# A change to a kernel

A Trainium2 kernel in Tile. Each change is traced through the code before it is run; then its result is given, and at the end why.

## The inputs

From the reference program:

~~~python
D_MODEL = 1024
BATCH = 1
SEQ = 512
DEPTH = 2
DEC_BATCH = 8
DEC_SEQ = 8
PAST_LEN = 2048
PAGE_SIZE = 128
N_META = 16
D_FF = 2816
SSD_HEADS = 8
SSD_HEAD_DIM = 64
SSD_INNER = SSD_HEADS * SSD_HEAD_DIM
SSD_GROUPS = 2
SSD_STATE = 64
SSD_CONV = 4
SSD_CONV_DIM = SSD_INNER + 2 * SSD_GROUPS * SSD_STATE
CHUNK = 128
SB_HEADS = 8
SB_HEAD_DIM = 64
SB_WIDTH = SB_HEADS * SB_HEAD_DIM
BLOCK_Q = 128
D_MIX = SSD_INNER + SB_WIDTH
IN_COLS = SSD_INNER + SSD_CONV_DIM + SSD_HEADS + 3 * SB_WIDTH
EPS = 1e-6
kernel_name = 'hymba_ssd_stickbreaking_macaron_step'
~~~

The reference program's inputs, by name, type and shape:

~~~text
x_prompt: float32 [1, 512, 1024]
x_sample: float32 [8, 8, 1024]
cache_k: float32 [2, 160, 128, 8, 64]
cache_v: float32 [2, 160, 128, 8, 64]
state_ssm: float32 [2, 8, 8, 64, 64]
state_conv: float32 [2, 8, 3, 768]
page_table: int32 [8, 16]
meta_tokens: float32 [16, 1024]
norm_ffn1: float32 [2, 1024]
ffn1_w_gu: float32 [2, 1024, 5632]
ffn1_w_down: float32 [2, 2816, 1024]
norm_mix: float32 [2, 1024]
w_in: float32 [2, 1024, 2824]
conv_w: float32 [2, 4, 768]
conv_b: float32 [2, 768]
dt_bias: float32 [2, 8]
A_log: float32 [2, 8]
D_skip: float32 [2, 8]
ssd_norm: float32 [2, 512]
q_norm: float32 [2, 64]
k_norm: float32 [2, 64]
sb_bias: float32 [2, 8]
sb_out_norm: float32 [2, 512]
w_out: float32 [2, 1024, 1024]
norm_ffn2: float32 [2, 1024]
ffn2_w_gu: float32 [2, 1024, 5632]
ffn2_w_down: float32 [2, 2816, 1024]
~~~

## The kernel

This version passes the check below. Parts that the changes do not touch are left out, as marked.

~~~python
from contextlib import ExitStack
import numpy as np
import concourse.bass as bass
import concourse.tile as tile
from concourse import mybir
F32 = mybir.dt.float32
F32R = mybir.dt.float32r
BF16 = mybir.dt.bfloat16
I32 = mybir.dt.int32
AF = mybir.ActivationFunctionType
ALU = mybir.AluOpType
PSUM = bass.MemoryType.PSUM
# ... lines 13 to 16 left out
NTOK = 592
NPHYS = 160
BIG = -30000.0
CHUNKS = [(0, 16), (16, 128), (144, 128), (272, 128), (400, 128), (528, 64)]
def const_arrays():
    p = np.arange(128)
    f = np.float32
# ... lines 24 to 30 stand in the diff
        for m in range(4):
            for h in range(8):
                hb[32 * q + h, m] = (p // 64 + 2 * m == h)
    c["hb"] = hb
    bs = np.zeros((128, 128))
# ... lines 36 to 38 left out
    t8 = np.zeros((128, 64))
    o8 = np.zeros((128, 64))
    q64 = np.arange(64)
    same = q64[:, None] // 8 == q64[None, :] // 8
    t8[:64] = same & (q64[:, None] <= q64[None, :])
    o8[:64] = same
    c["tri8"] = t8
# ... lines 46 to 52 stand in the diff
    dsel = np.zeros((128, 8))
    for h in range(8):
        dsel[h, h] = 1.0
# ... lines 56 to 64 left out
    same = q64[:, None] // 8 == q64[None, :] // 8
# ... lines 66 to 85 left out
class Kern:
    def __init__(self, tc, ctx, I, O, CA, CM):
        self.tc, self.nc, self.I, self.O = tc, tc.nc, I, O
        self.CA, self.CM = CA, CM
        pool = lambda name, bufs, **kw: ctx.enter_context(tc.tile_pool(name=name, bufs=bufs, **kw))
        self.cp = pool("cp", 1)
        self.ap = pool("ap", 14)
        self.xp = pool("xp", 1)
# ... lines 94 to 100 stand in the diff
        self.pq = pool("pq", 1, space=PSUM)
        self.pm = pool("pm", 2, space=PSUM)
        self.dr = pool("dr", 1, space=DRAM)
    def cst(self, shape, name, dt=F32):
        return self.cp.tile(shape, dt, name=name)
    def act(self, name, shape=None, dt=F32):
        return self.ap.tile(shape or [128, NTOK], dt, name=name, tag="a")
    def tmp(self, name, shape=None, dt=F32):
        return self.tp.tile(shape or [128, 620], dt, name=name, tag="t")
    XTAGS = ["dec", "dec", "hx", "hx", "e2", "xd", "xe", "yt"]
# ... lines 111 to 117 stand in the diff
        return self.xp.tile(shape, F32, name=name, tag=tag, bufs=self.XTAGS.count(tag))
    def xtiles(self):
        self.X = [self.xp.tile([128, NTOK], F32, name=f"x{k}", tag=t, bufs=self.XTAGS.count(t))
# ... lines 121 to 128 stand in the diff
        return self.pg.tile(shape or [128, 512], F32, name=name, tag="g")
    def pair(self, name):
        return [self.bank(f"{name}{h}") for h in range(2)]
    def own(self, tag, shape):
        return self.pq.tile(shape, F32, name=tag, tag=tag)
    def mis(self, shape, name="mis"):
        return self.pm.tile(shape, F32, name=name, tag="pm")
    def cols(self, c0, n):
        self.c0, self.n = c0, n
        self.c1 = c0 + 2 * n
    def hv(self, t):
        return t[:, self.c0:self.c1].rearrange("p (a n) -> p a n", a=2)
# ... lines 141 to 143 left out
    def times_r(self, ps, t, P=128):
# ... lines 145 to 147 left out
    def setup(self):
        nc, I = self.nc, self.I
# ... lines 150 to 155 left out
        self.ident = self.c_ident
# ... lines 157 to 167 left out
        self.eps = self.cst([128, 1], "eps")
        nc.vector.memset(self.eps, 1e-6)
        self.XH, self.XL = [None] * KD, [None] * KD
# ... lines 171 to 176 left out
        for nm, per in rows:
# ... lines 178 to 182 left out
        for nm in ("q_norm", "k_norm"):
# ... lines 184 to 201 left out
        self.hp = self.cst([128, 48], "hp")
        for i, nm in enumerate(("dt_bias", "A_log", "sb_bias")):
# ... lines 204 to 208 left out
        self.nb = self.cst([128, 16], "nb")
# ... lines 210 to 225 left out
        pt = I["page_table"]
        for g in range(16):
            nc.sync.dma_start(ptk[8 * g:8 * g + 8, :], pt[:, g].partition_broadcast(8))
        ptr = pt.rearrange("b (a x) -> x (b a)", x=4)
        for x in range(4):
            nc.sync.dma_start(ptv[32 * x:32 * x + 32, :], ptr[x].partition_broadcast(32))
        kf = self.cst([128, 8], "kf")
        vf = self.cst([128, 32], "vf")
        nc.vector.tensor_copy(kf, ptk)
        nc.vector.tensor_copy(vf, ptv)
# ... lines 236 to 255 stand in the diff
        self.Cbd = [self.cst([128, 2, 128], f"cbd{i}") for i in range(1)]
        for t in self.Cbd:
            nc.gpsimd.memset(t, 0.0)
        self.car = [self.cst([2, 4, 4, 8], f"car{i}") for i in range(2)]
        for t in self.car:
            nc.gpsimd.memset(t, 1.0)
        self.zero = self.cst([128, 1], "zero")
# ... lines 263 to 267 left out
    def load_x(self):
        nc, I = self.nc, self.I
        self.xtiles()
        src = [(I["meta_tokens"], 16, 0)]
        xp = I["x_prompt"][0]
# ... lines 273 to 311 left out
        self.XH[k], self.XL[k] = self.half("mh"), self.half("ml")
# ... lines 313 to 319 left out
        self.XH[k], self.XL[k] = self.half("xh"), self.half("xl")
# ... lines 321 to 330 left out
    def rsqrt(self, out, v):
# ... lines 332 to 336 left out
        nc.vector.scalar_tensor_tensor(out, v, 1.5, out, ALU.add, ALU.mult)
    def norm_end(self):
        nc = self.nc
        a, b = self.c0, self.c1
        ps = self.pair("nps")
# ... lines 342 to 348 stand in the diff
        self.rsqrt(R[:, a:b], rv[:, a:b])
        self.R = R
    def raw(self, src, r0, nk, c0, ncol):
        t = self.wp.tile([128, 4, 256], F32, name="raw", tag="raw")
        self.nc.sync.dma_start(t[:, 0:nk, 0:ncol],
                               src[r0:r0 + nk * 128, c0:c0 + ncol].rearrange("(k p) c -> p k c", p=128))
# ... lines 355 to 357 left out
        hi = self.wp.tile([128, 4, 128], F32R, name="whi", tag="whi")
# ... lines 359 to 371 left out
    def gemm(self, src, r0, nk, c0, XH, XL, done, wide=2):
        kcs = []
        k = 0
        while k < nk:
            n = min(4, nk - k)
            kcs.append((k, n))
            k += n
        raws = {}
        def part(k, n, m, ps):
            if k not in raws:
                raws[k] = self.raw(src, r0 + k * 128, n, c0, wide * 128)
            hi, lo = self.split(raws[k], n, m)
            self.mm3(ps, hi, lo, n, XH[k:], XL[k:], k == 0, k + n == nk)
        for m in range(wide):
            ps = self.pair("g")
            for k, n in kcs:
                part(k, n, m, ps)
            done(m, ps)
    def ffn(self, wgu, wdn, after):
        nc = self.nc
        a, b = self.c0, self.c1
        R = self.R
        XH, XL = list(self.XH), list(self.XL)
# ... lines 395 to 422 left out
    def mixer(self, l):
        nc, I, O = self.nc, self.I, self.O
        win = I["w_in"][l]
        R = self.R
        XH, XL = list(self.XH), list(self.XL)
        spill = self.dr.tile([KD, 128, NTOK], F32, name=f"spill{l}")
        for k in range(KD):
            nc.sync.dma_start(spill[k], self.X[k])
        self.l = l
        q = self.headed(win, 1288, "q_norm", "q")
        self.past_prepare(q)
# ... lines 434 to 448 stand in the diff
        if l == 1:
            self.cols(16, 288)
        self.mix_ssd()
        self.mix_sb(OT)
# ... lines 453 to 457 left out
        for half in range(2):
            for mp in range(4):
                def odone(mi, ps):
                    m = 2 * mp + mi
                    x = self.X[m]
                    for p, v in self.each(ps, x):
                        nc.vector.tensor_tensor(v, p, v, ALU.add)
                    if half:
                        self.norm_tile(m, "norm_ffn2", l)
                self.gemm(wo, half * 512, 4, mp * 256, MH[4 * half:], ML[4 * half:], odone)
        self.norm_end()
# ... lines 469 to 491 stand in the diff
            ps = self.pair("hb")
            for h in range(2):
                nc.tensor.matmul(ps[h][:, 0:self.n], self.c_hb[32 * h:32 * h + 32, m * 128:(m + 1) * 128],
                                 r[32 * h:32 * h + 32, 0:self.n], start=True, stop=True)
            for p, v2 in self.each(ps, T[m]):
                nc.vector.scalar_tensor_tensor(v2, v2, g, p, ALU.mult, ALU.mult)
# ... lines 498 to 504 stand in the diff
    def kv_dst(self, nm, b):
        if b < 5:
            n = 128 if b < 4 else 16
            return self.O[nm + "_prompt"][self.l, 0, b * 128:b * 128 + n].rearrange("t h d -> t (h d)"), b * 128, n
        return self.O[nm + "_sample"][self.l].rearrange("b t h d -> (b t) (h d)"), 528, 64
# ... lines 510 to 515 left out
    def values(self, win):
        nc, R = self.nc, self.R
        vt = []
        def done(m, ps):
# ... lines 520 to 524 left out
        self.V = []
# ... lines 526 to 531 left out
    def conv(self, win):
        nc, R, l, I, O = self.nc, self.R, self.l, self.I, self.O
        cs = self.small("cs", [128, 6, 24], bufs=1)
        sc = I["state_conv"][l].rearrange("b t c -> (b t) c")
        ps = self.mis([128, 6, 24], "csp")
        for h in range(2):
            t = self.tmp("cst", [24, 384])
            nc.sync.dma_start(t, sc[:, h * 384:(h + 1) * 384])
            for j in range(3):
                nc.tensor.transpose(ps[:, 3 * h + j, :], t[:, j * 128:(j + 1) * 128], self.ident[0:24, 0:24])
        nc.vector.tensor_copy(cs, ps)
        co = self.small("co", [128, 6, 27], bufs=1)
        self.XC = []
# ... lines 545 to 559 stand in the diff
            for t in range(1, 4):
                nc.vector.scalar_tensor_tensor(acc[:, 0:616], u[:, t:t + 616], w[t], acc[:, 0:616], ALU.mult, ALU.add)
            nc.scalar.activation(u[:, 0:616], acc[:, 0:616], AF.Sigmoid)
            xc = self.act("xc")
            nc.vector.tensor_tensor(xc[:, 0:528], acc[:, 0:528], u[:, 0:528], ALU.mult)
            av = acc[:, 531:619].rearrange("p (s c) -> p s c", c=11)[:, :, 0:8]
            uv = u[:, 531:619].rearrange("p (s c) -> p s c", c=11)[:, :, 0:8]
            nc.vector.tensor_tensor(xc[:, 528:592].rearrange("p (s c) -> p s c", c=8), av, uv, ALU.mult)
# ... lines 568 to 579 stand in the diff
        nc, R, l = self.nc, self.R, self.l
        rw = self.small("dtr", [128, 8, 8], bufs=1)
        nc.sync.dma_start(rw, win[:, 1280:1288].rearrange("(k p) c -> p k c", p=128))
# ... lines 583 to 589 stand in the diff
            wt.append(t)
        ps = self.pair("dtp")
        for k in range(KD):
            for i, x in enumerate((self.XH[k], self.XL[k])):
                for h in range(2):
                    nc.tensor.matmul(ps[h][:, 0:self.n], wt[k // 4][:, k % 4, :], self.hv(x)[:, h, :],
# ... lines 596 to 598 left out
        pt = self.mis([128, 6, 8], "dtt")
        nc.vector.memset(pt, 0.0)
        for c, (t0, L) in enumerate(CHUNKS):
            nc.tensor.matmul(pt[0:L, c, :], df[0:64, t0:t0 + L], self.c_dsel[0:64, :], start=True, stop=True)
        sm = lambda n: self.small(n, [128, 6, 8], bufs=1)
        x, e, t, t2, p, self.dt, self.dA = (sm(n) for n in ("dx", "de", "dtn", "dt2", "dp", "dtv", "dA"))
# ... lines 605 to 607 left out
        nc.scalar.activation(e, e, AF.Exp, scale=-1.0)
# ... lines 609 to 618 left out
        nc.vector.tensor_tensor(self.dA, self.dt, bc(self.nA[:, l * 8:l * 8 + 8]), ALU.mult)
    def scan(self):
        nc, l, I, O = self.nc, self.l, self.I, self.O
        hT = self.small("hT", [128, 256], bufs=1)
        for c, (t0, L) in enumerate(CHUNKS):
            self.chunk(c, t0, L, hT)
            if c == 4:
# ... lines 626 to 632 stand in the diff
                    for b in range(2):
                        nc.sync.dma_start(dst[a, :, b], ho[64 * a:64 * a + 64, b, :].rearrange("p (g n) -> p g n", g=2))
    def chunk(self, c, t0, L, hT):
        nc, l, I, O = self.nc, self.l, self.I, self.O
        XC = self.XC
        smp = c == 5
        tri = self.c_tri8[0:64, :] if smp else self.c_tri[0:L, 0:L]
# ... lines 640 to 651 stand in the diff
        nc.vector.tensor_tensor(te[0:L], pc[0:L, 8:16], csn[0:L], ALU.add)
        nc.scalar.activation(te[0:L], te[0:L], AF.Exp)
# ... lines 654 to 666 stand in the diff
        dec = []
        for g in range(2):
            pd = self.mis([128, 4, L], "pd")
            nc.tensor.matmul(pd[0:L], self.m_id[0:L, 0:L], msk.unsqueeze(1).to_broadcast([L, 4, L]), start=True, stop=False)
            for h in range(4):
                nc.tensor.matmul(pd[0:L, h, :], dA[:, 4 * g + h:4 * g + h + 1].to_broadcast([L, L]), tri,
                                 start=False, stop=(h == 3))
            d = self.ssd("dec", [128, 4, L])
            for h in range(4):
                nc.scalar.activation(d[0:L, h, :], pd[0:L, h, :], AF.Exp, bias=csn[0:L, 4 * g + h:4 * g + h + 1])
# ... lines 677 to 683 stand in the diff
            nc.vector.tensor_tensor(dec[g][0:L], dec[g][0:L], pS[0:L, g, :].unsqueeze(1).to_broadcast([L, 4, L]), ALU.mult)
        px = self.mis([128, 8, 64], "px")
        for j in range(4):
            nc.tensor.transpose(px[0:L, 2 * j:2 * j + 2, :].rearrange("p a d -> p (a d)"), XC[j][:, t0:t0 + L], self.ident)
        xd = self.ssd("xd", [128, 8, 64])
# ... lines 689 to 716 stand in the diff
                nc.tensor.matmul(pt2[64 * g:64 * g + 64, :], bt[0:L, 64 * g:64 * g + 64],
                                 xe[0:L, 4 * g:4 * g + 4, :].rearrange("p h d -> p (h d)"), start=True, stop=True)
            if c == 0:
                nc.vector.tensor_copy(hT, pt2)
            else:
                for g in range(2):
                    hg = hT[64 * g:64 * g + 64, :].rearrange("p (h d) -> p h d", h=4)
# ... lines 724 to 728 left out
    def sample_state(self, pO, cb, E2, bt, xe):
        nc, l, I, O = self.nc, self.l, self.I, self.O
        bm = []
        for g in range(2):
            t = self.ssd("bm", [64, 8, 64], "dec")
            nc.vector.tensor_tensor(t, bt[0:64, 64 * g:64 * g + 64].unsqueeze(1).to_broadcast([64, 8, 64]),
                                    self.c_seqm[0:64, :].unsqueeze(2).to_broadcast([64, 8, 64]), ALU.mult)
            bm.append(t)
        Ev = E2.rearrange("p (g b) t -> p b g t", g=2)
        for s2 in range(4):
            H0 = self.ssd("h0", [128, 2, 2, 2, 64], "hx")
            for s in range(2):
# ... lines 741 to 759 stand in the diff
                dst = O["ssm_sample"][l, 2 * s2 + s].rearrange("(g b a) p n -> (a p) g b n", g=2, b=2)
                for g in range(2):
                    nc.sync.dma_start(dst[:, g], H0[:, s, :, g, :])
    def normed(self, tiles, groups, gains, inv, k0):
        nc = self.nc
        a, b, n = self.c0, self.c1, self.n
        ss = self.mis([128, 296], "gs")
        for g, grp in enumerate(groups):
            for i, m in enumerate(grp):
                s = self.tmp("gsq")
# ... lines 770 to 776 stand in the diff
        v = self.tmp("gv", [128, 296])
        nc.scalar.activation(v[0:P, 0:n], ss[0:P, 0:n], AF.Identity, scale=inv, bias=self.eps[0:P])
        self.rsqrt(r[0:P, 0:n], v[0:P, 0:n])
        for g, grp in enumerate(groups):
            ps = self.pair("gb")
            for h in range(2):
                r0 = 64 * g + 32 * h
                nc.tensor.matmul(ps[h][:, 0:n], self.c_bsel[r0:r0 + 32, :], r[r0:r0 + 32, 0:n], start=True, stop=True)
            for m in grp:
                t = tiles[m]
# ... lines 787 to 806 stand in the diff
        self.normed(OT, [(0, 1, 2, 3)], lambda m: self.pcl("sb_out_norm", self.l, m), 1.0 / 512, 4)
    def sigmoids(self, be, st, z, bias, nbias):
        nc = self.nc
        nc.scalar.activation(be, z, AF.Sigmoid, scale=0.125, bias=bias)
        nc.scalar.activation(st, z, AF.Sigmoid, scale=-0.125, bias=nbias)
    def stay(self, st, rows, a, b):
        sv = st[0:rows, a + 1:b][:, ::-1]
        self.nc.vector.tensor_tensor_scan(sv, sv, self.zero[0:rows].to_broadcast([rows, b - a - 1]), 1.0, ALU.mult, ALU.add)
# ... lines 815 to 855 stand in the diff
        for hp in range(2):
            r0 = 64 * hp
            z = self.pair("z4")
            for m in range(4):
                for sgm in range(2):
                    nc.tensor.matmul(z[sgm][32 * m:32 * m + 32, 0:264], q[m][r0:r0 + 64, 496:528],
                                     k[m][r0:r0 + 64, 264 * sgm:264 * sgm + 264], start=True, stop=(sgm == 0),
# ... lines 863 to 869 stand in the diff
            self.stay(st, 128, 0, 528)
            nc.vector.tensor_tensor(be[:, 0:527], be[:, 0:527], st[:, 1:528], ALU.mult)
# ... lines 872 to 878 stand in the diff
            po = z[1][:, 256:320].rearrange("p (m q) -> p m q", m=4)
            for m in range(4):
                h = 2 * m + hp
                for kb in range(5):
                    if kb < 4:
                        lh, rh = V[kb][:, h * 64:(h + 1) * 64], wt[:, kb * 128 + 32 * m + 16:kb * 128 + 32 * m + 32]
# ... lines 885 to 888 left out
    def new_keys(self, q, k):
# ... lines 890 to 893 left out
        for hp in range(2):
            z = self.bank("zn", [64, 4, 64])
            r0 = 64 * hp
# ... lines 897 to 903 left out
        be = self.ssd("ben", [64, 8, 64], "xd")
        st = self.ssd("stn", [64, 8, 64], "xe")
        nc.scalar.activation(be, zs, AF.Sigmoid, scale=0.125)
        nc.scalar.activation(st, zs, AF.Sigmoid, scale=-0.125)
        for h in range(8):
            sv = st[:, h, 1:64][:, ::-1]
            nc.vector.tensor_tensor_scan(sv, sv, self.zero[0:64].to_broadcast([64, 63]), 1.0, ALU.mult, ALU.add)
        nc.vector.tensor_tensor(be[:, :, 0:63], be[:, :, 0:63], st[:, :, 1:64], ALU.mult)
        tot = self.small("totn", [64, 8], bufs=1)
        nc.vector.tensor_tensor(tot, st[:, :, 0], st[:, :, 1], ALU.mult)
        tb = self.ssd("tb", [64, 8, 64], "yt")
        nc.vector.tensor_copy(tb, tot.unsqueeze(2).to_broadcast([64, 8, 64]))
        pt = self.bank("ptn", [128, 4, 64])
# ... lines 917 to 935 stand in the diff
        for blk in range(4):
            ps = self.bank("rep", [128, 4, 64])
            for m in range(4):
# ... lines 939 to 941 left out
        self.oP = self.cp.tile([128, 4, 64], F32, name="oP", tag="oP")
    def past(self):
        for s in range(8):
            self.past_seq(s)
    def past_seq(self, s):
# ... lines 947 to 953 stand in the diff
        for half in range(2):
            sc = self.own("sc", [128, 2, 256])
# ... lines 956 to 962 stand in the diff
                    kns.append(kn.rearrange("p (t c) -> p t c", t=2))
                for quad in range(2):
                    kt = self.kv.tile([128, 4, 8, 32], F32, name="kt", tag="kt")
                    for u in range(2):
                        nc.vector.transpose(kt[:, 2 * u:2 * u + 2].rearrange("p t h i -> p t (h i)"),
                                            kns[u][:, :, 256 * quad:256 * quad + 256])
# ... lines 969 to 981 left out
        wts = []
        for quad in range(2):
# ... lines 984 to 986 left out
            pw = self.own("pw", [128, 4, 128])
            for cc in range(4):
                nc.tensor.transpose(pw[:, cc, :], be[quad][:, cc:512:4], self.ident)
            wt = self.kv.tile([128, 4, 16, 8], F32, name="wt", tag="wt")
# ... lines 991 to 999 left out
        nc.vector.tensor_tensor(car[:, 0], tv[:, 1], car[:, 1], ALU.mult)
        p2 = pw[:, 1, 0:2]
        nc.tensor.transpose(p2, car.rearrange("s a h q -> s (a h q)"), self.ident[0:2, 0:2])
# ... lines 1003 to 1025 stand in the diff
            for i in range(2):
                nc.tensor.matmul(pf[:, 2 * quad + i, :], obs[quad][:, i * 128:(i + 1) * 128], self.c_sel8, start=True, stop=True)
        nc.vector.tensor_copy(self.oP[:, :, 8 * s:8 * s + 8], pf)
    def run(self):
        I = self.I
# ... lines 1031 to 1054 left out
def build(nc, inputs):
    arrays, I, O = {}, {}, {}
# ... lines 1057 to 1059 left out
    for name, a in given.items():
        arrays["in_" + name] = a
        I[name] = nc.dram_tensor("in_" + name, a.shape, mybir.dt.from_np(a.dtype), kind="ExternalInput").ap()
    for name, shape in _OUTS:
        O[name] = nc.dram_tensor("out_" + name, shape, F32, kind="ExternalOutput").ap()
# ... lines 1065 to 1075 left out
~~~

## The check

Each version is built for the chip and then run in the instruction-level simulator with its race detector on. The run must end, and the outputs must be finite and agree with the reference within bounds. A version can fail by a data race, a semaphore race, a deadlock, NaN or inf, wrong values, a read of memory that it has not written, or a refusal by the build. The simulator fills memory that was never written with NaN and refuses most reads of bytes that still belong to an earlier tile. Tile gives a tile its slot at its first write; tiles of one tag take their slots in the order in which the code first writes them, while other ready work may be reordered; a deadlock over slots is found when the kernel is built.

## Change 1, to the kernel above

~~~diff
--- before.py
+++ after.py
@@ -24,7 +24,7 @@
     a32 = np.arange(32)
     c = {}
     c["ident"] = np.eye(128)
-    c["ones"] = np.ones((128, 128))
+    c["ones"] = np.ones((128, 1))
     c["qsel"] = np.stack([(p[:, None] // 64 + 2 * m == np.arange(32)[None, :]) for m in range(4)], 1)
     hb = np.zeros((128, 4, 128))
     for q in range(4):
@@ -46,7 +46,7 @@
     c["one8"] = o8
     c["srep"] = p[:, None] % 32 == p[None, :] % 32
     c["sel8"] = (p[:, None] % 8 == np.arange(8)[None, :])
-    c["mko"] = ((p[:, None] // 8) % 4 == np.arange(256)[None, :] // 64)
+    c["mko"] = ((p[:, None] // 8) % 4 == np.arange(4)[None, :])
     sm = np.zeros((128, 8))
     sm[:64] = q64[:, None] // 8 == np.arange(8)[None, :]
     c["seqm"] = sm
@@ -94,7 +94,6 @@
         self.hp_ = pool("xh", 16)
         self.wp = pool("wp", 3)
         self.tp = pool("tp", 6)
-        self.pp = pool("pp", 2)
         self.kv = pool("kv", 2)
         self.sm = pool("sm", 2)
         self.pg = pool("pg", 3, space=PSUM)
@@ -111,7 +110,7 @@
     def hidden(self, name):
         self.nh = (getattr(self, "nh", 0) + 1) % 16
         if self.nh < 2:
-            return self.kv.tile([128, NTOK], F32R, name=name, tag="kn")
+            return self.kv.tile([128, NTOK], F32R, name=name, tag="kn", bufs=6)
         return self.ap.tile([128, NTOK], F32R, name=name, tag="a")
     def ssd(self, name, shape, tag=None):
         tag = tag or name
@@ -121,8 +120,6 @@
                   for k, t in enumerate(self.XTAGS)]
     def half(self, name, dt=F32R, shape=None):
         return self.hp_.tile(shape or [128, NTOK], dt, name=name, tag="xh")
-    def att(self, name, shape=None):
-        return self.pp.tile(shape or [128, 528], F32, name=name, tag="p")
     def small(self, name, shape, dt=F32, bufs=None):
         return self.sm.tile(shape, dt, name=name, tag=name, bufs=bufs)
     def bank(self, name, shape=None):
@@ -236,20 +233,21 @@
         nc.vector.tensor_scalar(kf, kf, 128.0, self.c_koff, ALU.mult, ALU.add)
         nc.vector.tensor_scalar(vf, vf, 128.0, self.c_voff, ALU.mult, ALU.add)
         nc.vector.tensor_scalar(kf, kf, 0.5, None, ALU.mult)
+        nc.vector.tensor_scalar(vf, vf, 0.5, None, ALU.mult)
         self.kidx, self.vidx = [], []
         for l in range(2):
             ki = self.cst([128, 8, 8], f"ki{l}", I32)
             nc.vector.scalar_tensor_tensor(ki, kf.unsqueeze(2).to_broadcast([128, 8, 8]), float(l * NPHYS * 64),
                                            self.c_kt16[:, 0:8].unsqueeze(1).to_broadcast([128, 8, 8]),
                                            ALU.add, ALU.add)
-            vi = self.cst([128, 32, 4], f"vi{l}", I32)
-            nc.vector.scalar_tensor_tensor(vi, vf.unsqueeze(2).to_broadcast([128, 32, 4]), float(l * NPHYS * 128),
-                                           self.c_kt16[:, 0:4].unsqueeze(1).to_broadcast([128, 32, 4]),
+            vi = self.cst([128, 32, 2], f"vi{l}", I32)
+            nc.vector.scalar_tensor_tensor(vi, vf.unsqueeze(2).to_broadcast([128, 32, 2]), float(l * NPHYS * 64),
+                                           self.c_kt16[:, 0:2].unsqueeze(1).to_broadcast([128, 32, 2]),
                                            ALU.add, ALU.add)
             self.kidx.append(ki)
             self.vidx.append(vi)
         self.kflat = I["cache_k"].rearrange("l n (x k) h d -> (l n x) (k h d)", k=2)
-        self.vflat = I["cache_v"].rearrange("l n k h d -> (l n k) (h d)")
+        self.vflat = I["cache_v"].rearrange("l n (x k) h d -> (l n x) (k h d)", k=2)
         self.QBD = [self.cst([128, 16, 4, 8], f"qbd{i}") for i in range(1)]
         for t in self.QBD:
             nc.gpsimd.memset(t, 0.0)
@@ -342,7 +340,7 @@
         rv = self.tmp("rv")
         av = self.hv(self.acc)
         for h in range(2):
-            nc.tensor.matmul(ps[h][:, 0:self.n], self.c_ones, av[:, h, :], start=True, stop=True)
+            nc.tensor.matmul(ps[h][:, 0:self.n], self.c_ones.to_broadcast([128, 128]), av[:, h, :], start=True, stop=True)
         for p, v in self.each(ps, rv):
             nc.scalar.activation(v, p, AF.Identity, scale=1.0 / D, bias=self.eps)
         R = self.cp.tile([128, NTOK], F32, name="R", tag="R")
@@ -434,15 +432,18 @@
         self.past()
         self.conv(win)
         self.dts(win)
+        self.scan()
         k = self.headed(win, 1800, "k_norm", "k")
         self.k_out(k)
-        self.scan()
-        self.gates(win, XH, XL)
+        self.gate_in(win)
         self.values(win)
         OT = q
         self.prompt_tail(q, k)
         self.new_keys(q, k)
+        self.gates()
         self.prompt_attn(q, k, OT)
+        nc.vector.tensor_tensor(self.oP, self.oP, self.tn, ALU.mult)
+        nc.vector.tensor_tensor(self.oP, self.oP, self.on, ALU.add)
         for m in range(4):
             nc.gpsimd.tensor_copy(OT[m][:, 512:528], self.tail[:, m, :])
             nc.gpsimd.tensor_copy(OT[m][:, 528:592], self.oP[:, m, :])
@@ -469,23 +470,23 @@
     def headed(self, win, c0, gain, nm):
         nc, R, l = self.nc, self.R, self.l
         T = []
-        ss = self.mis([64, 296], "ss")
         def done(m, ps):
             t = self.act(nm)
             self.times_r(ps, t)
+            T.append(t)
+        for p in range(2):
+            self.gemm(win, 0, 8, c0 + p * 256, self.XH, self.XL, done)
+        ss = self.bank("ss")
+        for i, t in enumerate(T):
             s = self.tmp("hsq")
             nc.scalar.activation(s[:, self.c0:self.c1], t[:, self.c0:self.c1], AF.Square)
             sv = self.hv(s)
-            i = len(T)
             for h in range(2):
                 nc.tensor.matmul(ss[32 * h:32 * h + 32, 0:self.n], self.c_qsel[:, 32 * i:32 * i + 32], sv[:, h, :],
                                  start=(i == 0), stop=(i == 3))
-            T.append(t)
-        for p in range(2):
-            self.gemm(win, 0, 8, c0 + p * 256, self.XH, self.XL, done)
         r = self.tmp("hr", [64, 296])
         v = self.tmp("hv", [64, 296])
-        nc.scalar.activation(v[:, 0:self.n], ss[:, 0:self.n], AF.Identity, scale=1.0 / 64, bias=self.eps[0:64])
+        nc.scalar.activation(v[:, 0:self.n], ss[0:64, 0:self.n], AF.Identity, scale=1.0 / 64, bias=self.eps[0:64])
         self.rsqrt(r[:, 0:self.n], v[:, 0:self.n])
         g = self.pcl(gain, l, 0)
         for m in range(4):
@@ -498,7 +499,7 @@
         return T
     def tok_major(self, tiles, c, n, out):
         nc = self.nc
-        ps = self.mis([128, 512], "tm")
+        ps = self.bank("tm")
         for m in range(4):
             nc.tensor.transpose(ps[0:n, m * 128:(m + 1) * 128], tiles[m][:, c:c + n], self.ident)
         nc.scalar.activation(out[0:n, :], ps[0:n, :], AF.Copy)
@@ -545,15 +546,15 @@
         def done(m, ps):
             j = len(self.XC)
             u = self.tmp("u")
-            nc.gpsimd.memset(u[:, 0:3], 0.0)
+            nc.vector.memset(u[:, 0:3], 0.0)
             us = u[:, 531:619].rearrange("p (s c) -> p s c", c=11)
             nc.vector.tensor_tensor(u[:, 3:299], ps[0][:, 0:296], R[:, 0:296], ALU.mult)
             nc.vector.tensor_tensor(u[:, 299:531], ps[1][:, 0:232], R[:, 296:528], ALU.mult)
             nc.vector.tensor_tensor(us[:, :, 3:11], ps[1][:, 232:296].rearrange("p (s c) -> p s c", c=8),
                                     R[:, 528:592].rearrange("p (s c) -> p s c", c=8), ALU.mult)
-            nc.gpsimd.tensor_copy(us[:, :, 0:3], cs[:, j, :].rearrange("p (s c) -> p s c", c=3))
-            nc.gpsimd.tensor_copy(co[:, j, 0:3], u[:, 528:531])
-            nc.gpsimd.tensor_copy(co[:, j, 3:27].rearrange("p (s c) -> p s c", c=3), us[:, :, 8:11])
+            nc.vector.tensor_copy(us[:, :, 0:3], cs[:, j, :].rearrange("p (s c) -> p s c", c=3))
+            nc.scalar.activation(co[:, j, 0:3], u[:, 528:531], AF.Copy)
+            nc.scalar.activation(co[:, j, 3:27].rearrange("p (s c) -> p s c", c=3), us[:, :, 8:11], AF.Copy)
             acc = self.tmp("cacc")
             w = [self.pcl("conv_w", l, t * 6 + j) for t in range(4)]
             nc.scalar.activation(acc[:, 0:616], u[:, 0:616], AF.Identity, scale=w[0], bias=self.pcl("conv_b", l, j))
@@ -568,12 +569,12 @@
             self.XC.append(xc)
         for p in range(3):
             self.gemm(win, 0, 8, 512 + p * 256, self.XH, self.XL, done)
-        ps = self.pair("cop")
-        for j in range(6):
-            nc.tensor.transpose(ps[j // 3][0:27, (j % 3) * 128:(j % 3) * 128 + 128], co[:, j, :], self.ident)
         for h in range(2):
-            t = self.tmp("cot", [27, 384])
-            nc.vector.tensor_copy(t, ps[h][0:27, 0:384])
+            ps = self.mis([128, 512], "cop")
+            for j in range(3):
+                nc.tensor.transpose(ps[0:27, j * 128:j * 128 + 128], co[:, 3 * h + j, :], self.ident)
+            t = self.ssd("cot", [27, 384], "yt")
+            nc.vector.tensor_copy(t, ps[0:27, 0:384])
             nc.sync.dma_start(O["conv_prompt"][l, 0][:, h * 384:(h + 1) * 384], t[0:3, :])
             nc.sync.dma_start(O["conv_sample"][l].rearrange("b t c -> (b t) c")[:, h * 384:(h + 1) * 384], t[3:27, :])
     def dts(self, win):
@@ -583,7 +584,7 @@
         wt = []
         for h in range(2):
             t = self.wp.tile([128, 4, 128], F32R, name="whi", tag="whi")
-            nc.gpsimd.memset(t.bitcast(F32), 0.0)
+            nc.vector.memset(t.bitcast(F32), 0.0)
             s = rw[:, 4 * h:4 * h + 4, :]
             nc.scalar.activation(t[:, :, 0:8], s, AF.Copy)
             nc.vector.tensor_tensor(t[:, :, 32:40], s, t[:, :, 0:8].bitcast(F32), ALU.subtract)
@@ -626,7 +627,7 @@
                 ps = self.mis([128, 2, 128], "hps")
                 for b in range(2):
                     nc.tensor.transpose(ps[:, b, :], hT[:, b * 128:(b + 1) * 128], self.ident)
-                ho = self.tmp("ho", [128, 2, 128])
+                ho = self.ssd("ho", [128, 2, 128], "yt")
                 nc.vector.tensor_copy(ho, ps)
                 dst = O["ssm_prompt"][l, 0].rearrange("(g b a) p n -> a p b g n", g=2, b=2)
                 for a in range(2):
@@ -640,12 +641,13 @@
         msk = self.m_n8d[0:64, :] if smp else self.m_nd[0:L, 0:L]
         dA = self.dA[0:L, c, :]
         dt = self.dt[0:L, c, :]
-        pc = self.mis([128, 16], "pc")
+        pb = self.mis([128, 512], "pc")
+        pc, pt, pB = pb[:, 0:16], pb[0:8, 16:144], pb[:, 144:272]
         nc.tensor.matmul(pc[0:L, 0:8], tri, dA, start=True, stop=True)
         if smp:
             nc.tensor.matmul(pc[0:L, 8:16], self.c_one8[0:64, :], dA, start=True, stop=True)
         else:
-            nc.tensor.matmul(pc[:, 8:16], self.c_ones[0:L, :], dA, start=True, stop=True)
+            nc.tensor.matmul(pc[:, 8:16], self.c_ones[0:L].to_broadcast([L, 128]), dA, start=True, stop=True)
         csn = self.small("csn", [128, 8])
         te = self.small("te", [128, 8])
         nc.vector.tensor_scalar(csn[0:L], pc[0:L, 0:8], -1.0, None, ALU.mult)
@@ -654,13 +656,12 @@
         if not smp:
             cd = self.small("cd", [128, 8])
             nc.scalar.activation(cd, pc[:, 8:16], AF.Exp)
-        pt = self.mis([8, 128], "pct")
         nc.tensor.matmul(pt[:, 0:L], dA, tri, start=True, stop=True)
         cst = self.small("cst8", [8, 128], bufs=1)
         nc.vector.tensor_copy(cst[:, 0:L], pt[:, 0:L])
         E2 = self.ssd("e2", [128, 4, 128])
         if c > 0:
-            pe = self.bank("pe", [128, 4, 128])
+            pe = self.mis([128, 4, 128], "pe")
             for j in range(4):
                 nc.tensor.matmul(pe[:, j, 0:L], self.c_hb[0:8, j * 128:(j + 1) * 128], cst[:, 0:L], start=True, stop=True)
             nc.scalar.activation(E2[:, :, 0:L], pe[:, :, 0:L], AF.Exp)
@@ -677,7 +678,7 @@
             dec.append(d)
         cb = self.Cbd[0]
         for g in range(2):
-            nc.gpsimd.tensor_copy(cb[64 * g:64 * g + 64, g, 0:L], XC[5][64 * g:64 * g + 64, t0:t0 + L])
+            nc.scalar.copy(cb[64 * g:64 * g + 64, g, 0:L], XC[5][64 * g:64 * g + 64, t0:t0 + L])
         pS = self.mis([128, 2, L], "pS")
         nc.tensor.matmul(pS[0:L], XC[4][:, t0:t0 + L], cb[:, :, 0:L], start=True, stop=True)
         for g in range(2):
@@ -689,28 +690,33 @@
         nc.vector.tensor_tensor(xd[0:L], px[0:L], dt.unsqueeze(2).to_broadcast([L, 8, 64]), ALU.mult)
         xe = self.ssd("xe", [128, 8, 64])
         nc.vector.tensor_tensor(xe[0:L], xd[0:L], te[0:L].unsqueeze(2).to_broadcast([L, 8, 64]), ALU.mult)
-        pB = self.mis([128, 128], "pB")
         nc.tensor.transpose(pB[0:L, :], XC[4][:, t0:t0 + L], self.ident)
         bt = self.small("bt", [128, 128], bufs=1)
         nc.vector.tensor_copy(bt[0:L], pB[0:L])
-        pY = self.bank("pY", [128, 4, 128])
+        gb = lambda t: t.rearrange("p (g b) t -> p g b t", g=2)[:, :, :, 0:L]
+        pg = lambda t: t[:, :, :, 0:L].rearrange("p b g t -> p g b t")
+        yt = None
+        if 0 < c < 5:
+            pO = self.mis([128, 2, 2, 128], "pO")
+            for b in range(2):
+                nc.tensor.matmul(pO[:, b, :, 0:L], hT[:, b * 128:(b + 1) * 128], cb[:, :, 0:L], start=True, stop=True)
+            yt = self.ssd("yt", [128, 4, 128])
+            nc.vector.tensor_tensor(gb(yt), pg(pO), gb(E2), ALU.mult)
+        pY = self.mis([128, 4, 128], "pY")
         for h in range(8):
             nc.tensor.matmul(pY[64 * (h % 2):64 * (h % 2) + 64, h // 2, 0:L], xd[0:L, h, :],
                              dec[h // 4][0:L, h % 4, :], start=True, stop=True)
-        if c > 0:
-            pO = self.mis([128, 2, 2, 128], "pO")
-            if smp:
-                self.sample_state(pO, cb, E2, bt, xe)
-            else:
-                for b in range(2):
-                    nc.tensor.matmul(pO[:, b, :, 0:L], hT[:, b * 128:(b + 1) * 128], cb[:, :, 0:L], start=True, stop=True)
-            yt = self.ssd("yt", [128, 4, 128])
-            yv = yt.rearrange("p (g b) t -> p g b t", g=2)[:, :, :, 0:L]
-            nc.vector.tensor_tensor(yv, pO[:, :, :, 0:L].rearrange("p b g t -> p g b t"),
-                                    E2.rearrange("p (g b) t -> p g b t", g=2)[:, :, :, 0:L], ALU.mult)
+        if c == 0:
+            yt = pY
+        elif not smp:
             nc.vector.tensor_tensor(yt[:, :, 0:L], yt[:, :, 0:L], pY[:, :, 0:L], ALU.add)
         else:
-            yt = pY
+            yt = self.ssd("yt", [128, 4, 128])
+            nc.scalar.activation(yt[:, :, 0:L], pY[:, :, 0:L], AF.Copy)
+            pO = self.mis([128, 2, 2, 128], "pO")
+            self.sample_state(pO, cb, E2, bt, xe)
+            nc.vector.tensor_tensor(gb(E2), pg(pO), gb(E2), ALU.mult)
+            nc.vector.tensor_tensor(yt[:, :, 0:L], yt[:, :, 0:L], E2[:, :, 0:L], ALU.add)
         if not smp:
             pt2 = self.mis([128, 256], "pst")
             for g in range(2):
@@ -741,19 +747,21 @@
                 src = I["state_ssm"][l, 2 * s2 + s].rearrange("(g b a) p n -> (a p) g b n", g=2, b=2)
                 for g in range(2):
                     nc.sync.dma_start(H0[:, s, :, g, :], src[:, g])
-            pq = self.bank("pq", [128, 4, 2, 64])
-            for j in range(4):
-                nc.tensor.matmul(pq[:, j], xe[0:64, 2 * j:2 * j + 2, :].rearrange("p a d -> p (a d)"),
-                                 bm[j // 2][:, 2 * s2:2 * s2 + 2, :], start=True, stop=True)
             for s in range(2):
                 t0 = 8 * (2 * s2 + s)
-                ph = self.bank("ph", [128, 2, 128])
+                ph = self.mis([128, 2, 128], "ph")
                 for b in range(2):
                     nc.tensor.transpose(ph[:, b, :], H0[:, s, b].rearrange("p g n -> p (g n)"), self.ident)
                 hs = self.small("hs", [128, 2, 128], bufs=1)
                 nc.scalar.activation(hs, ph, AF.Copy)
                 for b in range(2):
                     nc.tensor.matmul(pO[:, b, :, t0:t0 + 8], hs[:, b, :], cb[:, :, t0:t0 + 8], start=True, stop=True)
+            pq = self.mis([128, 4, 2, 64], "pq")
+            for j in range(4):
+                nc.tensor.matmul(pq[:, j], xe[0:64, 2 * j:2 * j + 2, :].rearrange("p a d -> p (a d)"),
+                                 bm[j // 2][:, 2 * s2:2 * s2 + 2, :], start=True, stop=True)
+            for s in range(2):
+                t0 = 8 * (2 * s2 + s)
                 cde = Ev[:, :, :, t0 + 7]
                 nc.vector.tensor_tensor(H0[:, s], H0[:, s], cde.unsqueeze(3).to_broadcast([128, 2, 2, 64]), ALU.mult)
                 nc.vector.tensor_tensor(H0[:, s], H0[:, s], pq[:, :, s, :].rearrange("p (g b) n -> p b g n", g=2), ALU.add)
@@ -770,7 +778,7 @@
                 nc.scalar.activation(s[:, a:b], tiles[m][:, a:b], AF.Square)
                 for h in range(2):
                     r0 = 64 * g + 32 * h
-                    nc.tensor.matmul(ss[r0:r0 + 32, 0:n], self.c_ones[:, 0:32], self.hv(s)[:, h, :],
+                    nc.tensor.matmul(ss[r0:r0 + 32, 0:n], self.c_ones.to_broadcast([128, 32]), self.hv(s)[:, h, :],
                                      start=(i == 0), stop=(i == len(grp) - 1), skip_group_check=True)
         P = 64 * len(groups)
         r = self.tmp("gr", [128, 296])
@@ -787,20 +795,26 @@
                 for p, v2 in self.each(ps, t):
                     nc.vector.scalar_tensor_tensor(v2, v2, gains(m), p, ALU.mult, ALU.mult)
                 self.split_f(t, k0 + m)
-    def gates(self, win, XH, XL):
-        nc = self.nc
-        a, b = self.c0, self.c1
-        done_ = [0]
+    def gate_in(self, win):
+        nc = self.nc
+        self.zd = self.dr.tile([4, 128, NTOK], F32, name=f"zd{self.l}")
+        n = [0]
         def done(m, ps):
-            y = self.XC[done_[0]]
-            done_[0] += 1
-            z, s = self.tmp("z"), self.tmp("zsg")
+            z = self.tmp("zi")
             self.times_r(ps, z)
-            nc.scalar.activation(s[:, a:b], z[:, a:b], AF.Sigmoid)
-            nc.vector.tensor_tensor(z[:, a:b], z[:, a:b], s[:, a:b], ALU.mult)
-            nc.vector.tensor_tensor(y[:, a:b], y[:, a:b], z[:, a:b], ALU.mult)
+            nc.sync.dma_start(self.zd[n[0]], z[:, 0:NTOK])
+            n[0] += 1
         for p in range(2):
-            self.gemm(win, 0, 8, p * 256, XH, XL, done)
+            self.gemm(win, 0, 8, p * 256, self.XH, self.XL, done)
+    def gates(self):
+        nc = self.nc
+        for m in range(4):
+            y = self.XC[m]
+            z, s = self.tmp("z", [128, NTOK]), self.tmp("zsg", [128, NTOK])
+            nc.sync.dma_start(z, self.zd[m])
+            nc.scalar.activation(s, z, AF.Sigmoid)
+            nc.vector.tensor_tensor(z, z, s, ALU.mult)
+            nc.vector.tensor_tensor(y, y, z, ALU.mult)
     def mix_ssd(self):
         self.normed(self.XC, [(0, 1), (2, 3)], lambda m: self.pcl("ssd_norm", self.l, m), 1.0 / 256, 0)
     def mix_sb(self, OT):
@@ -815,41 +829,53 @@
     def prompt_attn(self, q, k, OT):
         i = 0
         for m in range(4):
-            for hp in range(2):
-                for blocks in ((3,), (2, 0), (1,)):
-                    self.head_blocks(q, k, OT, m, hp, blocks, i)
-                    i += 1
-    def head_blocks(self, q, k, OT, m, hp, blocks, i):
+            for blocks in ((3,), (2, 0), (1,)):
+                self.pair_blocks(q, k, OT, m, blocks, i)
+                i += 1
+    EARLY = ["g", "g", "pm", "g", "pm"]
+    LATE = ["g", "sc", "pm", "pw", "g", "po", "g", "pm"]
+    def zbank(self, i):
+        t = self.EARLY[i % 5] if i < 10 else self.LATE[(i - 10) % 8]
+        pool = self.pg if t == "g" else self.pm if t == "pm" else self.pq
+        return pool.tile([128, 512], F32, name="z", tag=t)
+    def pair_blocks(self, q, k, OT, m, blocks, i):
         nc, l, V = self.nc, self.l, self.V
-        h, r0 = 2 * m + hp, 64 * hp
-        tag = ("dec", "hx", "p")[i % 3]
-        alloc = (lambda nm: self.att(nm, [128, 512])) if tag == "p" else (lambda nm: self.ssd(nm, [128, 512], tag))
-        z = self.bank("z")
+        z = [self.zbank(2 * i + hp) for hp in range(2)]
         o = 0
         seg = []
         for b in blocks:
-            n = 128 * (b + 1)
-            nc.tensor.matmul(z[:, o:o + n], q[m][r0:r0 + 64, 128 * b:128 * b + 128], k[m][r0:r0 + 64, 0:n],
-                             start=True, stop=False, skip_group_check=True)
-            nc.tensor.matmul(z[:, o + n - 128:o + n], self.m_id, self.m_ns, start=False, stop=True, skip_group_check=True)
-            seg.append((b, o, n))
-            o += n
-        be, st = alloc("be"), alloc("st")
-        c = 8 * l + h
-        self.sigmoids(be[:, 0:o], st[:, 0:o], z[:, 0:o], self.hp[:, 32 + c:33 + c], self.nb[:, c:c + 1])
+            seg.append((b, o, 128 * (b + 1)))
+            o += 128 * (b + 1)
         for b, s0, n in seg:
-            self.stay(st, 128, s0, s0 + n)
-            nc.vector.tensor_tensor(be[:, s0:s0 + n - 1], be[:, s0:s0 + n - 1], st[:, s0 + 1:s0 + n], ALU.mult)
-        for kb in range(o // 128):
-            nc.tensor.transpose(z[:, kb * 128:(kb + 1) * 128], be[:, kb * 128:(kb + 1) * 128], self.ident)
-        wt = self.kv.tile([128, 512], F32, name="wp", tag="wp", bufs=1)
-        nc.scalar.activation(wt[:, 0:o], z[:, 0:o], AF.Copy)
+            for hp in range(2):
+                r0 = 64 * hp
+                nc.tensor.matmul(z[hp][:, s0:s0 + n], q[m][r0:r0 + 64, 128 * b:128 * b + 128], k[m][r0:r0 + 64, 0:n],
+                                 start=True, stop=False, skip_group_check=True)
+            for hp in range(2):
+                nc.tensor.matmul(z[hp][:, s0 + n - 128:s0 + n], self.m_id, self.m_ns, start=False, stop=True,
+                                 skip_group_check=True)
+        be, st, wt = [], [], []
+        for hp in range(2):
+            e, s = self.half("be", F32, [128, 512]), self.half("st", F32, [128, 512])
+            c = 8 * l + 2 * m + hp
+            self.sigmoids(e[:, 0:o], s[:, 0:o], z[hp][:, 0:o], self.hp[:, 32 + c:33 + c], self.nb[:, c:c + 1])
+            for b, s0, n in seg:
+                self.stay(s, 128, s0, s0 + n)
+                nc.vector.tensor_tensor(e[:, s0:s0 + n - 1], e[:, s0:s0 + n - 1], s[:, s0 + 1:s0 + n], ALU.mult)
+            for kb in range(o // 128):
+                nc.tensor.transpose(z[hp][:, kb * 128:(kb + 1) * 128], e[:, kb * 128:(kb + 1) * 128], self.ident)
+            w = self.kv.tile([128, 512], F32, name="wp", tag="wp", bufs=3)
+            nc.scalar.activation(w[:, 0:o], z[hp][:, 0:o], AF.Copy)
+            wt.append(w)
         for b, s0, n in seg:
-            zo = z[r0:r0 + 64, 128 * b:128 * b + 128]
             for kb in range(b + 1):
-                nc.tensor.matmul(zo, V[kb][:, h * 64:(h + 1) * 64], wt[:, s0 + kb * 128:s0 + kb * 128 + 128],
-                                 start=(kb == 0), stop=(kb == b))
-            nc.vector.tensor_copy(OT[m][r0:r0 + 64, 128 * b:128 * b + 128], zo)
+                for hp in range(2):
+                    h = 2 * m + hp
+                    nc.tensor.matmul(z[hp][64 * hp:64 * hp + 64, 128 * b:128 * b + 128], V[kb][:, h * 64:(h + 1) * 64],
+                                     wt[hp][:, s0 + kb * 128:s0 + kb * 128 + 128], start=(kb == 0), stop=(kb == b))
+            for hp in range(2):
+                r = slice(64 * hp, 64 * hp + 64)
+                nc.vector.tensor_copy(OT[m][r, 128 * b:128 * b + 128], z[hp][r, 128 * b:128 * b + 128])
     def prompt_tail(self, q, k):
         nc, l, V = self.nc, self.l, self.V
         self.tail = self.small("tail", [128, 4, 16], bufs=1)
@@ -863,7 +889,7 @@
                                      skip_group_check=True)
             nc.tensor.matmul(z[1][:, 232:264], self.m_id, self.m_n4, start=False, stop=True, skip_group_check=True)
             c = 2 * l + hp
-            be, st = self.att("be4"), self.att("st4")
+            be, st = self.half("be4", F32, [128, 528]), self.half("st4", F32, [128, 528])
             for sgm in range(2):
                 v = slice(264 * sgm, 264 * sgm + 264)
                 self.sigmoids(be[:, v], st[:, v], z[sgm][:, 0:264], self.bt4[:, c:c + 1], self.bt4[:, 4 + c:5 + c])
@@ -872,7 +898,7 @@
             for kb in range(4):
                 nc.tensor.transpose(z[0][:, kb * 128:(kb + 1) * 128], be[:, kb * 128:(kb + 1) * 128], self.ident)
             nc.tensor.transpose(z[1][0:16, 0:128], be[:, 512:528], self.ident)
-            wt = self.kv.tile([128, 512], F32, name="wp", tag="wp", bufs=1)
+            wt = self.kv.tile([128, 512], F32, name="wp", tag="wp", bufs=3)
             nc.scalar.activation(wt, z[0], AF.Copy)
             w5 = self.small("w5", [16, 128], bufs=1)
             nc.scalar.activation(w5, z[1][0:16, 0:128], AF.Copy)
@@ -917,19 +943,20 @@
         for m in range(4):
             nc.tensor.matmul(pt[:, m, :], tb[:, 2 * m:2 * m + 2, :].rearrange("p a d -> p (a d)"), self.ident[0:64, 0:64],
                              start=True, stop=True)
+        self.tn = self.small("tn", [128, 4, 64], bufs=1)
+        self.on = self.small("on", [128, 4, 64], bufs=1)
+        nc.scalar.activation(self.tn, pt, AF.Copy)
         pw = self.bank("pwn", [64, 8, 64])
         for h in range(8):
             nc.tensor.transpose(pw[:, h, :], be[:, h, :], self.ident[0:64, 0:64])
-        wt = self.kv.tile([128, 512], F32, name="wp", tag="wp", bufs=1)
+        wt = self.kv.tile([128, 512], F32, name="wp", tag="wp", bufs=3)
         wv = wt[0:64, :].rearrange("p (h q) -> p h q", h=8)
         nc.scalar.activation(wv, pw, AF.Copy)
         po = self.bank("pon", [128, 4, 64])
         for h in range(8):
             nc.tensor.matmul(po[64 * (h % 2):64 * (h % 2) + 64, h // 2, :], self.V[5][0:64, h * 64:(h + 1) * 64],
                              wv[:, h, :], start=True, stop=True)
-        t = self.oP
-        nc.vector.tensor_tensor(t, t, pt, ALU.mult)
-        nc.vector.tensor_tensor(t, t, po, ALU.add)
+        nc.scalar.activation(self.on, po, AF.Copy)
     def past_prepare(self, q):
         nc = self.nc
         self.rep = self.cp.tile([128, 4, 4, 64], F32, name="rep", tag="rep")
@@ -947,7 +974,7 @@
         nc, l = self.nc, self.l
         qbd = self.QBD[0]
         for a in range(4):
-            nc.gpsimd.tensor_copy(qbd[32 * a:32 * a + 32, :, a, :].rearrange("p (b m) q -> p b m q", b=4),
+            nc.scalar.copy(qbd[32 * a:32 * a + 32, :, a, :].rearrange("p (b m) q -> p b m q", b=4),
                                   self.rep[32 * a:32 * a + 32, :, :, 8 * s:8 * s + 8])
         be = [self.kv.tile([128, 512], F32, name="pbe", tag="pb", bufs=4) for _ in range(2)]
         st = [self.kv.tile([128, 512], F32, name="pst", tag="pb", bufs=4) for _ in range(2)]
@@ -956,7 +983,7 @@
             for tb in range(2):
                 kns = []
                 for u in range(2):
-                    kn = self.kv.tile([128, 1024], F32, name="kn", tag="kn")
+                    kn = self.kv.tile([128, 1024], F32, name="kn", tag="kn", bufs=6)
                     i = 4 * half + 2 * tb + u
                     nc.gpsimd.indirect_dma_start(kn, None, self.kflat,
                                                  bass.IndirectOffsetOnAxis(ap=self.kidx[l][:, s, i:i + 1], axis=0))
@@ -1003,23 +1030,28 @@
         cq = self.small("cq", [128, 2])
         nc.vector.tensor_copy(cq, p2)
         po = self.own("po", [128, 2, 256])
-        for cc in range(4):
+        for e in range(2):
             vs = []
             for a in range(4):
-                v = self.kv.tile([128, 512], F32, name="v", tag="v", bufs=6)
+                v = self.kv.tile([128, 2, 512], F32, name="v", tag="kn", bufs=6)
                 i = s * 4 + a
-                nc.gpsimd.indirect_dma_start(v, None, self.vflat,
-                                             bass.IndirectOffsetOnAxis(ap=self.vidx[l][:, i, cc:cc + 1], axis=0))
+                nc.gpsimd.indirect_dma_start(v.rearrange("p k c -> p (k c)"), None, self.vflat,
+                                             bass.IndirectOffsetOnAxis(ap=self.vidx[l][:, i, e:e + 1], axis=0))
                 vs.append(v)
-            for quad in range(2):
-                for a in range(4):
-                    nc.tensor.matmul(po[32 * a:32 * a + 32, quad, :], wts[quad][:, a, 4 * cc:4 * cc + 4].rearrange("p h q -> p (h q)"),
-                                     vs[a][:, 256 * quad:256 * quad + 256], start=(cc == 0 and quad == 0),
-                                     stop=(cc == 3 and quad == 1), skip_group_check=True)
+            for j in range(2):
+                cc = 2 * e + j
+                for quad in range(2):
+                    for a in range(4):
+                        nc.tensor.matmul(po[32 * a:32 * a + 32, quad, :],
+                                         wts[quad][:, a, 4 * cc:4 * cc + 4].rearrange("p h q -> p (h q)"),
+                                         vs[a][:, j, 256 * quad:256 * quad + 256], start=(cc == 0 and quad == 0),
+                                         stop=(cc == 3 and quad == 1), skip_group_check=True)
         obs = []
         for quad in range(2):
             ob = self.small("ob", [128, 256], bufs=2)
-            nc.vector.scalar_tensor_tensor(ob, po[:, quad], cq[:, quad:quad + 1], self.c_mko, ALU.mult, ALU.mult)
+            nc.vector.scalar_tensor_tensor(ob.rearrange("p (h d) -> p h d", h=4), po[:, quad].rearrange("p (h d) -> p h d", h=4),
+                                           cq[:, quad:quad + 1], self.c_mko.unsqueeze(2).to_broadcast([128, 4, 64]),
+                                           ALU.mult, ALU.mult)
             obs.append(ob)
         pf = po[:, 0, 0:32].rearrange("p (m q) -> p m q", m=4)
         for quad in range(2):
~~~

### Trace

1. Hunks in the diff's order.
- Constants: `ones` becomes [128,1] and `mko` becomes [128,4].
- Pools: `pp` and `att` go; `kn` gets `bufs=6`.
- V gather: `vf` is halved, `vi` is [128,32,2], and `vflat` rows hold two tokens.
- `norm_end`, `normed`: `c_ones` is broadcast as the stationary operand.
- `mixer`: `scan` comes before k, gates split into `gate_in` and `gates`, and the `oP` merge moves later.
- `headed`, `tok_major`: PSUM from tag `g`.
- `conv`, `dts`: engine changes; `cop` in `pm`, `cot` in `yt`.
- `chunk`, `sample_state`: `pc`, `pt`, `pB` share one bank; `pe`, `pO`, `pY`, `ph`, `pq` all sit in `pm`.
- Attention: `pair_blocks` with two z banks, `be`/`st` in `xh`, `wp` with 3 slots.
- `new_keys`: `tn` and `on` are saved.
- `past_seq`: `qbd` copied on ScalarE, v in `kn`, broadcast `c_mko`.

2. Constants. `(p // 8) % 4 == arange(256) // 64` repeats each of four flags 64 times. The new operand `self.c_mko.unsqueeze(2).to_broadcast([128, 4, 64])` gives the same value at column 64h+d. `po` is the only PSUM tensor of that instruction. A [128,1] ones column with step 0 yields the same sums. `[0:L].to_broadcast([L, 128])` has L partitions, matching dA. Whether an omitted line uses more columns of `c_ones` cannot be seen.

3. V indices. Are pairs addressed correctly? K uses `kf*0.5 + l*NPHYS*64 + kt16[0:8]` over the same two-token row form. The old V index was 128·page + voff + cc, cc = 0..3. The new one is half of the base, plus 160·64·l, plus e. Exactness needs an even voff; its defining line is omitted, but four consecutive tokens per partition across 32 partitions of a page imply 4·(p%32). Row index 64·page + 2·(p%32) + e then holds tokens 4·(p%32) + 2e + j, and the matmul uses `cc = 2 * e + j`. First trip e=0, j=0 is cc=0; last is cc=3. The row width is 2·8·64 = 1024, equal to `v.rearrange("p k c -> p (k c)")`.

4. Slots of `kn`. One sequence writes eight kn tiles, then eight v tiles, six slots. For e=0 four v tiles are held together; e=1 takes the two others, and its third waits for an e=0 release. That release needs only e=0 matmuls, issued earlier and dependent on no e=1 gather. The po flags keep the order cc, quad, a: the quad-0, cc-0 matmul clears each quadrant's bits, so quad 1 overwrites on its first write and all later trips accumulate.

5. `pm` has two slots. Does `pb`, held from `pc` to `bt`, starve the chunk? The other slot serves `pe` (freed by the exp into E2), `pd` twice, `pS`, `px`, each finished before the next is written. A strict rotation would make the third tile want `pb`'s slot, but slots come from a free pool, so the freed one is taken. After `nc.vector.tensor_copy(bt[0:L], pB[0:L])` both can be free. For c=0, pY and pt2 coexist: two. For c=1..4, pO and pY coexist: two; the add frees pY, and pt2 follows. For c=5 pY is copied to yt first, then pO stays while ph, ph, pq use the other slot in turn. The count never reaches three.

6. One bank for `pc`, `pt`, `pB`. Can a start flag spoil an open sum? The Trainium skill's PSUM page says a first matmul clears bits, not data, over the bank's written quadrants. Every group here is one start-and-stop matmul or transpose, so nothing remains to be accumulated. Columns 0:16, 16:144 and 144:272 are disjoint and take 1088 bytes. Tile orders same-bank accesses of different engines.

7. `sample_state` order. ph now reads both halves of H0 before the updates, and pq follows. Each s has its own H0 slice, so the state read is still the old one. `cde = Ev[:, :, :, t0 + 7]` must read the decay before E2 is overwritten; `nc.vector.tensor_tensor(gb(E2), pg(pO), gb(E2), ALU.mult)` comes after the call. `bm` takes the two `dec` slots, which pY has already finished reading. pO columns 0..63 are all written by t0 = 0, 8, ..., 56, exactly what L=64 reads.

8. Tag `yt` has one slot. cot twice, then yt for c=1..4, ho after chunk 4, yt for c=5, then `tb`. Each earlier user ends in a DMA or add issued before the next first write. No cycle.

9. `scan` and gates. Scan reads XC and dt, produced before it; k enters `ap` later, with the same or fewer live tiles. `gate_in` stores the ungated projection to `zd`. Are all 592 columns written? `cols(16, 288)` is set only after attention, and conv's literal 296 halves show full width here. `gates` reads `self.zd[m]` in order m=0..3, matching n[0]. The DRAM tile is a Tile tile like `spill`, so write and read are ordered. XC[0..3] gating still precedes `mix_ssd`.

10. `headed`. All four T are made first, then one `ss` bank accumulates i=0..3 in quadrants 0 and 1. Quadrants are independent, so two open groups are legal. ss is freed by the Identity read; the `hb` pair fits three `g` slots.

11. `xh` slots. XH and XL can fill sixteen. Their last readers are the k, gate and value gemms, all before `prompt_tail` writes be4. Even if six V tiles live there, ten remain, and a pair needs four. No user waits on a later one.

12. `pair_blocks`. i=0 gives g,g; i=5 gives indices 10 and 11, g and sc; i=11 gives 22 and 23, pm and pw. Two z tiles never exceed a tag's slots. For blocks (2,0), columns are 0:384 and 384:512; the mask for segment b=2 finishes before segment b=0's start clears bits. The two 64-row tiles write different banks. Two `wp` tiles fit in three slots. The z overwrite follows the Copy that read it. OT aliases q: block b is overwritten only after both heads' scores for b were read, and remaining blocks use other columns.

13. `oP`. `tn` and `on` are written by ScalarE from pt and po before those banks go; `oP*tn + on` after attention repeats the old arithmetic before the OT copies. `nc.scalar.copy` for qbd and cb is SBUF to SBUF with matching partitions.

14. Space: kn/v 20480 to 24576 bytes, wp +4096, tn/on +2048, pp −4224, constants −1516, vi −512. The net is near +4 KB. The full total depends on omitted allocations and cannot be formed. PSUM stays 3+3+2 = 8 banks.

15. Weighing. No fault was met. The riskiest new access is the shared `pb` in a two-slot pool, closed by the `bt` copy preceding pO and pY together. Remaining doubt lies in SBUF space and unseen lines, so the forecast is a pass.

Verdict before the run: it passes the check (chance of passing: 77 in 100).

### Result

The version passed the check.

## Why change 1 passed

A near version deadlocked:

~~~text
DeadlockException: Deadlock detected!
Tile h0_8119 (needed by I-8120, InstDMACopy from kernel.py::744) is waiting for a slot of tag 'hx' of pool 'xp' (bufs=2); all of that tag's slots are held by h0_8055, h0_8087.
Tile bm_8051 (needed by I-8052, InstTensorTensor from kernel.py::735) is waiting for a slot of tag 'dec' of pool 'xp' (bufs=2); all of that tag's slots are held by dec_8016, dec_8027.
Tile whi_10015 (needed by I-10017, InstActivation from kernel.py::359) is waiting for a slot of tag 'whi' (without tag= or offset=, a tile's tag is its name) of pool 'wp' (bufs=3); all of that tag's slots are held by whi_9917, whi_9949, whi_9983.
[cut]
~~~

From that version to this one:

~~~diff
--- before.py
+++ after.py
@@ -694,23 +694,28 @@
         bt = self.small("bt", [128, 128], bufs=1)
         nc.vector.tensor_copy(bt[0:L], pB[0:L])
-        if c > 0:
+        gb = lambda t: t.rearrange("p (g b) t -> p g b t", g=2)[:, :, :, 0:L]
+        pg = lambda t: t[:, :, :, 0:L].rearrange("p b g t -> p g b t")
+        yt = None
+        if 0 < c < 5:
             pO = self.mis([128, 2, 2, 128], "pO")
-            if smp:
-                self.sample_state(pO, cb, E2, bt, xe)
-            else:
-                for b in range(2):
-                    nc.tensor.matmul(pO[:, b, :, 0:L], hT[:, b * 128:(b + 1) * 128], cb[:, :, 0:L], start=True, stop=True)
+            for b in range(2):
+                nc.tensor.matmul(pO[:, b, :, 0:L], hT[:, b * 128:(b + 1) * 128], cb[:, :, 0:L], start=True, stop=True)
             yt = self.ssd("yt", [128, 4, 128])
-            yv = yt.rearrange("p (g b) t -> p g b t", g=2)[:, :, :, 0:L]
-            nc.vector.tensor_tensor(yv, pO[:, :, :, 0:L].rearrange("p b g t -> p g b t"),
-                                    E2.rearrange("p (g b) t -> p g b t", g=2)[:, :, :, 0:L], ALU.mult)
+            nc.vector.tensor_tensor(gb(yt), pg(pO), gb(E2), ALU.mult)
         pY = self.mis([128, 4, 128], "pY")
         for h in range(8):
             nc.tensor.matmul(pY[64 * (h % 2):64 * (h % 2) + 64, h // 2, 0:L], xd[0:L, h, :],
                              dec[h // 4][0:L, h % 4, :], start=True, stop=True)
-        if c > 0:
+        if c == 0:
+            yt = pY
+        elif not smp:
             nc.vector.tensor_tensor(yt[:, :, 0:L], yt[:, :, 0:L], pY[:, :, 0:L], ALU.add)
         else:
-            yt = pY
+            yt = self.ssd("yt", [128, 4, 128])
+            nc.scalar.activation(yt[:, :, 0:L], pY[:, :, 0:L], AF.Copy)
+            pO = self.mis([128, 2, 2, 128], "pO")
+            self.sample_state(pO, cb, E2, bt, xe)
+            nc.vector.tensor_tensor(gb(E2), pg(pO), gb(E2), ALU.mult)
+            nc.vector.tensor_tensor(yt[:, :, 0:L], yt[:, :, 0:L], E2[:, :, 0:L], ALU.add)
         if not smp:
             pt2 = self.mis([128, 256], "pst")
~~~

The weak place is chunk 5. `sample_state` allocates `bm` in tag `dec`, whose two slots hold the chunk's decay tiles. Those are freed only when the `pY` matmuls have read `dec[h // 4]`.

Here the `pY` loop precedes the call. `nc.scalar.activation(yt[:, :, 0:L], pY[:, :, 0:L], AF.Copy)` then empties `pY`, so `pO` holds one `pm` slot while `ph` and `pq` use the other.

The near version called `self.sample_state(pO, cb, E2, bt, xe)` before `pY = self.mis(...)`. The message shows `bm_8051` waiting on `dec_8016` and `dec_8027`. `pq` reads `bm`, and `pY` shares tag `pm` with `pq` but comes after it in code. Tiles of one tag are first written in code order, so `pY` could not go ahead to free `dec`: a cycle. `h0_8119` waits because `h0_8055` and `h0_8087` need `pq` for their updates. The `whi_10015` wait is likely a consequence; the cut message does not show its link.

The deciding rule is the check's first-write order per tag, with the message naming the full slots. The kernel before the change was protected by `pY` being a `bank` tile computed before `sample_state`. The build rejected the near version, so no program reached a chip.

The trace in hindsight. The forecast was right. Step 7 decided it: "which pY has already finished reading" is the ordering the near version lacked, and step 5 adds that `pY` is copied out before `pO`. Neither spelled out the `pm` and `dec` cycle.

Step 12 is false in "i=11 gives 22 and 23, pm and pw": indices 12 and 13 modulo 8 are 4 and 5, so `g` and `po`. Its slot conclusion survives.

Step 3 inferred voff and step 11 guessed where V lives; both lean on unprinted lines. Step 5's free pool is how Tile hands out slots, not something the kernel's lines show. The pass settles the open SBUF total and the V indices for the simulator.

To carry over. When a helper needs more slots of a tag at once than its caller's tiles leave free, check that the last readers of those tiles come before the call, or else that those readers neither depend on the helper's own tiles nor have outputs that queue behind them in another shared tag.
